# A change to a kernel

A Trainium2 kernel in raw Bass. Each change is traced through the code before it is run; then its result is given, and at the end why.

## The inputs

From the reference program:

~~~python
D_MODEL = 1024
BATCH = 1
SEQ = 1024
DEPTH = 1
CHUNK = 64
ATTN_HEAD_DIM = 64
ATTN_HEADS = (D_MODEL // 2) // ATTN_HEAD_DIM
ATTN_WIDTH = ATTN_HEADS * ATTN_HEAD_DIM
LEFT_CHUNKS = 8
BAND_CHUNKS = LEFT_CHUNKS + 1
REL_CLIP = 128
DN_HEAD_DIM = 128
DN_HEADS = (D_MODEL - ATTN_WIDTH) // DN_HEAD_DIM
DN_WIDTH = DN_HEADS * DN_HEAD_DIM
CONV_K = 4
FFN_HIDDEN = -(-8 * D_MODEL // (3 * 256)) * 256
IN_COLS = 3 * ATTN_WIDTH + 4 * DN_WIDTH + 2 * DN_HEADS
EPS = 1e-6
kernel_name = 'hymba_chunked_attn_gated_deltanet_block'
_drawn_inputs = setup_inputs
def setup_inputs(seed: int = 0) -> dict:
    key = jax.random.key(seed)
    ks = jax.random.split(key, 17)
    f32 = jnp.float32
    def nrm(k, shape, scale):
        return jax.random.normal(k, shape, f32) * scale
    def gain(k, n):
        return 1.0 + 0.01 * jax.random.normal(k, (DEPTH, n), f32)
    x = jax.random.normal(ks[0], (BATCH, SEQ, D_MODEL), f32)
    dt = jnp.exp(jax.random.uniform(ks[9], (DEPTH, DN_HEADS), f32, math.log(1e-3), math.log(1e-1)))
    return {
        'x': x,
        'norm_mix_g': gain(ks[1], D_MODEL),
        'w_in': nrm(ks[2], (DEPTH, D_MODEL, IN_COLS), D_MODEL ** -0.5),
        'attn_q_norm_g': gain(ks[3], ATTN_HEAD_DIM),
        'attn_k_norm_g': gain(ks[4], ATTN_HEAD_DIM),
        'rel_bias': nrm(ks[5], (DEPTH, 2 * REL_CLIP + 1, ATTN_HEADS), 0.1),
        'attn_out_norm_g': gain(ks[6], ATTN_WIDTH),
        'conv_w': nrm(ks[7], (DEPTH, CONV_K, 3 * DN_WIDTH), CONV_K ** -0.5),
        'a_log': jnp.log(jax.random.uniform(ks[8], (DEPTH, DN_HEADS), f32, 1.0, 16.0)),
        'dt_bias': dt + jnp.log(-jnp.expm1(-dt)),
        'dn_out_norm_g': gain(ks[10], DN_HEAD_DIM),
        'w_out': nrm(ks[11], (DEPTH, D_MODEL, D_MODEL), D_MODEL ** -0.5),
        'norm_ffn_g': gain(ks[12], D_MODEL),
        'w_gate': nrm(ks[13], (DEPTH, D_MODEL, FFN_HIDDEN), D_MODEL ** -0.5),
        'w_up': nrm(ks[14], (DEPTH, D_MODEL, FFN_HIDDEN), D_MODEL ** -0.5),
        'w_down': nrm(ks[15], (DEPTH, FFN_HIDDEN, D_MODEL), FFN_HIDDEN ** -0.5),
    }
def setup_inputs(seed=0):
    import zlib
    import numpy as np
    out = dict(_drawn_inputs(seed))
    spreads = {}
    factors = {'norm_mix_g': 4.31,
     'attn_q_norm_g': 7.999,
     'attn_k_norm_g': 8.0,
     'attn_out_norm_g': 64.0,
     'dn_out_norm_g': 31.357,
     'norm_ffn_g': 34.616,
     'rel_bias': 8.0}
    for name, (base, spread) in spreads.items():
        noise = np.random.default_rng([zlib.crc32(name.encode()), seed]).standard_normal(out[name].shape)
        drawn = base * np.exp(spread * noise) if base else spread * noise
        out[name] = __import__('jax').numpy.asarray(drawn.astype(out[name].dtype))
    for name, factor in factors.items():
        out[name] = (out[name] * factor).astype(out[name].dtype)
    return out
~~~

## The kernel

This version passes the check below. Parts that the changes do not touch are left out, as marked.

~~~python
from contextlib import ExitStack
import numpy as np
import concourse.bass as bass
from concourse import mybir
F32 = mybir.dt.float32
F32R = mybir.dt.float32r
ACT = mybir.ActivationFunctionType
ALU = mybir.AluOpType
ds = bass.ds
P = 128
T = 1024
D = 1024
NT = T // P
KT = D // P
HALF = 512
CHUNK = 64
DHA = 64
NHA = 8
# ... lines 19 to 26 left out
NF = FFN // P
# ... lines 28 to 31 left out
Q0, K0, V0, DQ0, DK0, DV0, Z0, NPROJ = 0, 4, 8, 12, 16, 20, 24, 28
U_GATES, U_TILE = 0, 1
U_OUT = U_TILE + NPROJ
N_UNITS = U_OUT + KT
# ... lines 36 to 39 left out
NPF = NF // 2
GATE, UP = 0, 1
ORDER = (1, 5, 7, 6, 2, 3, 4)
FIRST_PAIR = ((0, 1), (1, 1), (0, 2), (1, 2), (0, 5), (1, 5), (0, 7), (1, 7), (0, 6), (1, 6), (0, 3), (1, 3), (0, 4), (1, 4))
# ... lines 44 to 51 stand in the diff
DOWN_RAW_AT = {1: 0, 2: 2, 3: 3}
DOWN_ORDER = (1, 6, 2, 5, 7, 3, 4)
# ... lines 54 to 59 stand in the diff
             {"v_sum": 1, "u_sum": 2, "h11": 3, "c12": 4, "c22": 5, "h12": 6, "h22": 7, "c21": 8, "h21": 9,
              "sum_1": 10, "sum_3": 11, "sum_2": 12, "sum_4": 13})
# ... lines 62 to 64 left out
def dve_count(u, step, p):
    return len(DVE_STEPS[u]) * p + (DVE_STEPS if p else DVE_STEPS_0)[u][step]
S_DVE = {name: n + 1 for n, name in enumerate((
# ... lines 68 to 73 left out
def ge(eng, sem, value):
    if isinstance(value, int) and value <= 0:
        return
    eng.wait_ge(sem, value)
def at(t, per=1, plus=0):
    i, off = t
    return off * per + plus if i is None else i * (2 * per) + (off * per + plus)
def wait_apart(eng, sem, value, passed):
    if isinstance(value, int):
        ge(eng, sem, value)
    else:
# ... lines 85 to 91 stand in the diff
        def sem(name):
            return ctx.enter_context(nc.semaphore(name))
# ... lines 94 to 99 left out
        gq_col = sb("gq_col", [P, 1])
        gk_col = sb("gk_col", [P, 1])
# ... lines 102 to 117 left out
        def overlapped(*layouts):
            got = []
            for layout in layouts:
                with ExitStack() as stack:
                    got.append([sb(n, s, d, stack) for n, s, d in layout])
            return got
# ... lines 124 to 130 left out
        RAW, RAWG = raw_l[0], rawg_l[0]
        (split_l, hb_l) = overlapped([("SPLIT", [P, 2, 2, D], F32R)], [("HB", [P, 8, HALF], F32)])
        ctx.enter_context(nc.sbuf_tensor("region_split", [P, 4 * D], F32))
        SPLIT, HB = split_l[0], hb_l[0]
# ... lines 135 to 142 left out
        with ExitStack() as stack:
            HT = sb("HT", [P, 2, KT, T], F32R, stack)
# ... lines 145 to 151 stand in the diff
        DG, DB, KS, EX, DD, BR, PP, WT, VNEW, OSQ, ORS, STATE, NL, KB, VBD, IN, QD, KD, UT, TT = dna
# ... lines 153 to 165 stand in the diff
        PROJ = proj_l[0]
        LO, X2, HI, gain_ffn_bc, FXN, FJUNK = late_l
# ... lines 168 to 176 stand in the diff
        JUNK = PROJ[:, 16, :]
        EXT = PROJ[:, 15, :]
        ones, ones_pair = PROJ[:, 14, 0:P], PROJ[:, 14, P:2 * P]
# ... lines 180 to 182 left out
        ps = ctx.enter_context(nc.psum_tensor("ps", [P, 8, HALF], F32))
# ... lines 184 to 191 left out
        raw_in = [sem("raw_in0"), sem("raw_in1")]
        hi_done, split_done, unit_used = sem("hi_done"), sem("split_done"), sem("unit_used")
        nrm = {w: {n: sem(f"norm_{w}_{n}") for n in
# ... lines 195 to 199 left out
        def bank_pair(slot, base=0):
            b = base + 2 * slot
            return ps[:, b:b + 2, :]
        def unit_dma(sp, j, slot):
            sp.dma_start(RAW[:, slot, :], units[j, :, :] if isinstance(j, int)
                         else units[ds(j, 1), :, :].rearrange("u p n -> (u p) n")).then_inc(raw_in[slot], 16)
        def unit_split(pool, slot, turn, used, j, dst=None):
# ... lines 207 to 242 left out
        def columns_unit(pe, slot, bank, right, first=0, end=T):
# ... lines 244 to 254 left out
        def row_products(pe, bank, left, unit, first=True, last=True):
# ... lines 256 to 268 left out
        G = {n: sem("gate_" + n) for n in ("in", "act", "dve", "cum")}
        S = {n: sem("dn_" + n) for n in
             ("diag", "ks", "rows", "ex", "br", "exl", "sub", "pre", "dec", "qd", "gram", "in", "db", "nl", "turned",
              "kb", "kd", "vb", "u_masked", "u_first", "u_turned", "t_first", "wt_mm", "wt",
              "new_mm", "new", "out_mm", "kv_mm", "st", "osq", "osum", "oln", "ors", "of", "mixed")}
# ... lines 274 to 283 stand in the diff
            nt = min(qb + 1, BAND)
            return qb, s, nt, qb + 1 - nt
        def heads(bank):
# ... lines 287 to 299 left out
        def proj_banks(j):
            return PROJ[:, ds(j, 1), :].rearrange("p a (b c) -> p (a b) c", c=HALF)
        def out_bank(t):
            return 2 * t if t < 4 else 2 * (t % 2)
# ... lines 304 to 310 stand in the diff
                        ("s32", 0), ("add", 7), ("scale", 7)]
# ... lines 312 to 316 left out
        with nc.Block() as block:
            def down_load(sp, q):
                x, p = DOWN[q]
                i = DOWN_ORDER[x]
                s = q % RAWS
                if q >= RAWS:
# ... lines 323 to 336 stand in the diff
                    sp.dma_start(XIN[:, m, :], x[m * P:(m + 1) * P, :]).then_inc(x_in[m], 16)
                    if m == 1:
                        unit_dma(sp, 0, 0)
                    if m == 3:
                        unit_dma(sp, 1, 1)
                for half in range(2):
                    sp.dma_start(gq_col[half * 64:(half + 1) * 64, :], gain_q).then_inc(small_in, 16)
                    sp.dma_start(gk_col[half * 64:(half + 1) * 64, :], gain_k).then_inc(small_in, 16)
                sp.dma_start(gdn_col[:, :], gain_dn).then_inc(small_in, 16)
                sp.dma_start(gain_att_col[:, :], gain_att).then_inc(small_in, 16)
# ... lines 347 to 356 stand in the diff
                sp.wait_ge(S["qd"], NT)
# ... lines 358 to 360 left out
                for j in range(2 * ((U_OUT + 3) // 2), N_UNITS):
# ... lines 362 to 368 stand in the diff
                        F["kept_a" if t < 4 else "kept_b" if t < 6 else "raw_d_free"], 16)
# ... lines 370 to 394 stand in the diff
                        for t in range(NT):
                            sp.dma_start((XRA if t < 4 else XRB)[:, t % 4, :], kept[t * P:(t + 1) * P, :]).then_inc(R["x_in"], 16)
                    down_load(sp, q)
# ... lines 398 to 407 left out
            def dn_pool(pool, t):
# ... lines 409 to 427 left out
                pool.tensor_tensor(UT[:, p, :, :], NL[:, p, :, :], over_heads(level_mask[:, 0, :]),
                                   ALU.mult).then_inc(S["u_masked"], 1)
                pool.wait_ge(S["u_masked"], at(t, 1, 1))
                pool.tensor_tensor(UT[:, p, :, :], UT[:, p, :, :], over_heads(ident[:, :]),
                                   ALU.add).then_inc(S["u_first"], 1)
                wait_apart(pool, S["out_mm"], at(t, 1, 1), passed_pool)
# ... lines 434 to 461 stand in the diff
            def down_b(q, part):
                s = q % SLOTS
                return S324[:, s // 4, part, s % 4, :]
# ... lines 465 to 471 left out
            def _(pool):
# ... lines 473 to 525 left out
                for k in range(2, KT):
# ... lines 527 to 532 left out
                    if k == 4:
# ... lines 534 to 565 stand in the diff
                                       ALU.subtract).then_inc(R["b_lo"], 1)
# ... lines 567 to 658 left out
            def s1_act(act, m):
                act.wait_ge(F["s_dve"], S_DVE[f"s1_{m}"])
                act.activation(HI[:, 0:4, m * P:(m + 1) * P], X2[:, m - 4, HALF:T].rearrange("p (k c) -> p k c", c=P),
                               ACT.Copy).then_inc(F["s_act"], 1)
            def s_act(act, k, two):
                act.wait_ge(F["s_dve"], S_DVE[f"s{(3, 2, 4)[k]}_{two}"])
# ... lines 665 to 678 stand in the diff
                if i == 1:
                    act.wait_ge(F["prod"], n + 1)
                    if p:
                        act.wait_ge(B[u]["dve"], dve_count(u, "c21", p - 1))
                    act.activation((UV0, UV1)[u][:, 0, :], bank, ACT.Copy).then_inc(B[u]["act"], 1)
                if i == 5:
                    act.wait_ge(F["prod"], n + 1)
                    if p:
                        act.wait_ge(B[u]["dve"], dve_count(u, "c22", p - 1))
# ... lines 688 to 703 stand in the diff
                product_act(act, n)
            def down_act(act, q):
                x, p = DOWN[q]
                if q >= SLOTS:
# ... lines 708 to 714 stand in the diff
                act.activation(down_b(q, 0), RAB[:, q % RAWS, 1, :], ACT.Copy).then_inc(R["hi"], 1)
            def block_passed(eng, q):
                x, p = DOWN[q]
                if p == NPF - 1:
                    eng.wait_ge(R["done"], 4 * (x + 1))
# ... lines 720 to 726 left out
            def _(act):
# ... lines 728 to 772 left out
                def dn_qk_tile(t):
                    conv_tile(act, t, proj_tile(at(t)), lambda: side_scale(act, back(t, 1), back(t, 5), 1))
# ... lines 775 to 784 stand in the diff
                                   scale=taps[:, j - DQ0, CONV - 1:CONV]).then_inc(conv_first, 1)
                    if j == DV0:
                        side_scale(act, (None, DV0 - 1), (None, DV0 - 5), 1)
# ... lines 788 to 854 left out
                for step, m in FFN_NORM_ACT:
# ... lines 856 to 864 left out
                    else:
                        weight_cast(act, m)
# ... lines 867 to 885 stand in the diff
                down_act(act, 0)
                step_act(act, NPROD - 3)
# ... lines 888 to 912 left out
            def conv_taps(dve, t):
                dve.wait_ge(conv_first, at(t, 1, 1 - DQ0))
                for d in range(1, CONV):
                    y = PROJ[:, ds(at(t), 1), d:T].rearrange("p a c -> p (a c)")
                    if d > 1:
                        dve.wait_ge(conv_tap, at(t, 2, d - 1 - 2 * DQ0))
                    dve.scalar_tensor_tensor(
# ... lines 920 to 925 stand in the diff
                ge(dve, S["in"], at(t))
                dve.tensor_tensor(DD[:, :, :], heads(4), over_cols(tile_cols(gcum, at(t))),
                                  ALU.subtract).then_inc(S["sub"], 1)
# ... lines 929 to 1003 left out
            def part_dve(dve, m):
                dve.wait_ge(nrm["ffn"]["hi"], m + 1)
                bank = ps[:, 5 + 2 * (m % 2), :]
                dve.tensor_tensor(X2[:, m - 4, HALF:T], bank, X2[:, m - 4, 0:HALF], ALU.add).then_inc(F["s_dve"], 1)
# ... lines 1008 to 1021 left out
                dve.tensor_tensor(w, a_part(0, 0, two), w, ALU.subtract).then_inc(F["s_dve"], 1)
                dve.wait_ge(F["s_dve"], S_DVE[f"s3half_{two}"])
                dve.tensor_tensor(w, w, a_part(1, 0, two), ALU.add).then_inc(F["s_dve"], 1)
# ... lines 1025 to 1027 left out
                dve.tensor_tensor(w, w, a_part(0, 0, two), ALU.subtract).then_inc(F["s_dve"], 1)
                dve.wait_ge(F["s_dve"], S_DVE[f"s2half_{two}"])
                dve.tensor_tensor(w, w, a_part(1, 0, two), ALU.subtract).then_inc(F["s_dve"], 1)
# ... lines 1031 to 1033 left out
                dve.tensor_tensor(w, a_part(0, 4, two), w, ALU.subtract).then_inc(F["s_dve"], 1)
                dve.wait_ge(F["s_dve"], S_DVE[f"s4half_{two}"])
                dve.tensor_tensor(w, w, a_part(1, 4, two), ALU.add).then_inc(F["s_dve"], 1)
# ... lines 1037 to 1040 left out
            def product_dve(dve, n):
                p, u, i = PRODUCTS[n]
                bank = ps[:, 4 * u + BANK_AT[i], :]
                U, V = (UV0, UV1)[u][:, 0, :], (UV0, UV1)[u][:, 1, :]
                if i == 7:
                    dve.wait_ge(F["prod"], n + 1)
                    dve.wait_ge(B[u]["act"], act_count(u, "v", p))
                    dve.tensor_tensor(V, bank, V, ALU.add).then_inc(B[u]["dve"], 1)
                if i == 6:
                    dve.wait_ge(F["prod"], n + 1)
                    dve.wait_ge(B[u]["act"], act_count(u, "u", p))
                    dve.tensor_tensor(U, bank, U, ALU.add).then_inc(B[u]["dve"], 1)
# ... lines 1053 to 1093 stand in the diff
                dve.wait_ge(F["down_t"], 4 * p + 1)
                dve.tensor_tensor(RAWD[:, 1, :], RAWD[:, 3, :], RAWD[:, 1, :], ALU.subtract).then_inc(F["down_t"], 1)
                dve.wait_ge(F["down_t"], 4 * p + 2)
                dve.tensor_tensor(RAWD[:, 3, :], RAWD[:, 3, :], RAWD[:, 0, :], ALU.subtract).then_inc(F["down_t"], 1)
                dve.wait_ge(F["down_t"], 4 * p + 3)
                dve.tensor_tensor(RAWD[:, 2, :], RAWD[:, 2, :], RAWD[:, 3, :], ALU.subtract).then_inc(F["down_t"], 1)
# ... lines 1100 to 1120 left out
            def _(dve):
# ... lines 1122 to 1153 left out
                dve.scalar_tensor_tensor(out=gstep[:, :, :], in0=gstep[:, :, :], scalar=-1.0,
                                         in1=alog_row[:, :].unsqueeze(1).to_broadcast([P, NT, NHD]),
                                         op0=ALU.mult, op1=ALU.mult).then_inc(G["dve"], 1)
                dve.tensor_scalar(gq_col[:, :], gq_col[:, :], float(DHA) ** -0.5, None, ALU.mult).then_inc(J["q_gain"], 1)
                dve.wait_ge(J["q_gain"], 1)
                def attention_qk(t, gain):
# ... lines 1160 to 1173 stand in the diff
                                        ).then_inc(G["dve"], 1)
                conv_taps(dve, (None, DQ0))
# ... lines 1176 to 1182 left out
                dve.scalar_tensor_tensor(out=nbeg[:, :, :], in0=nbeg[:, :, :], scalar=-1.0, in1=beta[:, :, :],
                                         op0=ALU.mult, op1=ALU.mult).then_inc(G["dve"], 1)
                side_split(dve, (None, DQ0), (None, DQ0 - 4))
                def dn_qk(t, scale, split=True):
                    conv_taps(dve, t)
# ... lines 1188 to 1198 stand in the diff
                        conv_taps(dve, (None, j))
                        side_back(dve, j - 1)
                side_back(dve, DV0 + 3)
# ... lines 1202 to 1204 left out
                with dve.Fori(0, NPAIR // 2) as i:
                    dve.tensor_copy(KA[:, 0, :], proj_tile(i * 2 + K0)).then_inc(J["q"], 1)
                    dve.tensor_copy(QB[:, 0, :], proj_tile(i * 2 + Q0)).then_inc(J["q"], 1)
                    for u in range(2 * NU + 3):
# ... lines 1209 to 1215 left out
                        if u < 2 * NU:
                            slot = u // NU
# ... lines 1218 to 1448 left out
            def dn_pe(pe, t, before, after):
# ... lines 1450 to 1463 left out
                for lv in range(1, LEVELS):
# ... lines 1465 to 1482 left out
                    for c in range(2):
# ... lines 1484 to 1488 left out
                        for h in range(2):
                            if lv < LEVELS - 1:
                                bank, left, right = 2 * c + 1, UT[:, p, 2 * c + h, :], PP[:, 2 * c + h, :]
                            else:
                                bank, left, right = 2 * c, PP[:, 2 * c + h, :], UT[:, p, 2 * c + h, :]
# ... lines 1494 to 1510 left out
            def left_block(i, part, k):
                if i in (3, 6, 7):
                    return S324[:, {7: 0, 6: 1, 3: 2}[i], part, k, :]
                t, cols = (HI, LO)[part], slice(0, HALF) if i in (1, 2) else slice(HALF, T)
                return t[:, k + (4 if i in (2, 4) else 0), cols]
            def product_pe(pe, n):
                p, u, i = PRODUCTS[n]
                bank = 4 * u + BANK_AT[i]
# ... lines 1519 to 1539 left out
                if i == 4:
                    pe.wait_ge(B[u]["dve"], dve_count(u, "v_sum", p))
# ... lines 1542 to 1548 stand in the diff
            def down_pe(pe, q):
                x, p = DOWN[q]
                i = DOWN_ORDER[x]
                bank = 4 if i in (6, 5, 3) else 0
# ... lines 1553 to 1699 left out
def kernel(x, norm_mix_g, w_in, attn_q_norm_g, attn_k_norm_g, rel_bias, attn_out_norm_g, conv_w, a_log, dt_bias,
# ... lines 1701 to 1721 left out
    args = {n: nc.dram_tensor(n, a.shape, F32, kind="ExternalInput").ap() for n, a in arrays.items()}
    bias_ext = nc.dram_tensor("bias_ext", (NHA, 6 * P), F32, kind="Internal").ap()
# ... lines 1724 to 1732 stand in the diff
~~~

## The check

Each version is built for the chip and then run in the instruction-level simulator with its race detector on. The run must end, and the outputs must be finite and agree with the reference within bounds. A version can fail by a data race, a semaphore race, a deadlock, NaN or inf, wrong values, a read of memory that it has not written, or a refusal by the build. The simulator fills memory that was never written with NaN and refuses most reads of bytes that still belong to an earlier tile.

## Change 1, to the kernel above

~~~diff
--- before.py
+++ after.py
@@ -44,8 +44,22 @@
 PRODUCTS = [(0, u, i) for u, i in FIRST_PAIR] + [(p, u, i) for p in range(1, NPF) for u in (GATE, UP) for i in ORDER]
 PLACE = {key: n for n, key in enumerate(PRODUCTS)}
 NPROD = len(PRODUCTS)
-RING = 4
-RAW_AT = {1: 0, 5: 0, 6: 0, 2: 1, 4: 1, 7: 2, 3: 3}
+RING, BLOCKS = 7, 8
+RAW_AT = {1: 0, 2: 1, 3: 3}
+SUM_AT = {5: 0, 4: 1, 7: 2, 6: 3}
+QUADS = [(p, u) for p in range(NPF) for u in range(2)]
+QUAD_BUFS, QUAD_LAG, DOWN_LAG = 3, 4, 15
+QUADS_OF = {}
+for _j in range(16):
+    for _n in range(2 if _j % 2 and _j < 12 else 1):
+        QUADS_OF.setdefault(_j, []).append(sum(map(len, QUADS_OF.values())))
+NQUAD = len(QUADS)
+def quad_count(k):
+    return 16 * (k // QUAD_BUFS + 1)
+def quads_before(slot):
+    return len(range(slot, NQUAD, QUAD_BUFS)) if slot < QUAD_BUFS else 0
+def block_count(n):
+    return 16 * (quads_before(n % RAWS) + n // RAWS + 1)
 BANK_AT = {1: 0, 2: 0, 6: 1, 5: 2, 3: 2, 7: 3, 4: 3}
 HID_AT = {1: 0, 2: 1, 4: 2, 5: 3, 6: 4, 7: 5, 3: 6}
 DOWN_AT = {5: 0, 7: 1, 4: 2, 6: 3}
@@ -54,6 +68,8 @@
 DOWN = [(x, p) for x in range(len(DOWN_ORDER)) for p in range(NPF)]
 NDOWN = len(DOWN)
 SLOTS, RAWS = 8, 4
+def down_in_count(q):
+    return 16 * (quads_before(q % RAWS) + len(range(q % RAWS, NPROD, RAWS)) + 2 * (q // RAWS + 1))
 ACT_STEPS = ({"u": 1, "v": 2, "g11": 3, "g12": 4, "g22": 5, "g21": 6}, {"u": 1, "v": 2})
 ACT_STEPS_0 = ({"u": 1, "g11": 2, "v": 3, "g12": 4, "g22": 5, "g21": 6}, {"u": 1, "v": 2})
 DVE_STEPS = ({"v_sum": 1, "u_sum": 2, "c12": 3, "c22": 4, "c21": 5},
@@ -85,7 +101,7 @@
         eng.wait_ge(sem, value)
         eng.sem_inc(passed, 1)
 def hymba_block(nc, x, units, gain_mix, gain_q, gain_k, bias_rev, gain_att, conv_w, a_log, dt_bias,
-                gain_dn, gain_ffn, w_gate, w_up, w_down, bias_ext, bias_rows, kept, hidden, down_t, out):
+                gain_dn, gain_ffn, w_gate, w_up, w_down, bias_ext, bias_rows, kept, hidden, down_t, sums, out):
     with ExitStack() as ctx:
         def sb(name, shape, dt=F32, stack=ctx):
             return stack.enter_context(nc.sbuf_tensor(name, shape, dt))
@@ -145,7 +161,7 @@
         (att, dna, outs, ffn1, ffn2) = overlapped(
             att_layout, dn_layout,
             [("WO", [P, KT - 2, 2, D], F32R)],
-            [("S324", [P, 3, 2, 4, HALF], F32R), ("WR", [P, RING, 2, HALF], F32R)],
+            [("S324", [P, 3, 2, 4, HALF], F32R), ("WR", [P, 4, 2, HALF], F32R)],
             [("pad_s", [P, 2, 2, 4, HALF], F32), ("UVD", [P, 2, 4, HALF], F32)])
         ctx.enter_context(nc.sbuf_tensor("region1", [P, 2 * KT * T], F32))
         _, QB, KA, VB, BIAS, SX, PT = att
@@ -153,13 +169,15 @@
         WO = outs[0]
         S324, WR = ffn1
         UVD = ffn2[1]
-        (proj_l, late_l, mix_l, sq_l, uv_l, rawu_l, xr_l) = overlapped(
+        (proj_l, late_l, mix_l, sq_l, uv_l, wx_l, hb1_l, rawu_l, xr_l) = overlapped(
             [("PROJ", [P, NPROJ, T], F32)],
             [("LO", [P, KT, T], F32R), ("X2", [P, NT, T], F32), ("HI", [P, KT, T], F32R), ("gain_ffn_bc", [P, T], F32),
              ("FXN", [P, 2, T], F32), ("FJUNK", [P, T], F32)],
             [("MIX", [P, KT, T], F32)],
             [("pad_sq", [P, DV0 + 2, T], F32), ("SQS", [P, 2, T], F32R)],
-            [("pad_uv", [P, 3 * KT + 1, T], F32), ("UV1", [P, 2, HALF], F32)],
+            [("pad_uv", [P, 3 * KT, T], F32), ("UV1", [P, 2, HALF], F32)],
+            [("pad_wx", [P, 3 * KT + 1, T], F32), ("WX", [P, RING - 4, 2, HALF], F32R)],
+            [("pad_hb", [P, KT, T], F32), ("HB1", [P, 8, HALF], F32)],
             [("pad_raw", [P, KT, T], F32), ("RAB", [P, RAWS, 2, HALF], F32), ("RAWU", [P, 4, HALF], F32),
              ("RAWD", [P, 4, HALF], F32)],
             [("pad_x", [P, 4, T], F32), ("XRA", [P, 4, T], F32), ("pad_y", [P, 12, T], F32), ("XRB", [P, 4, T], F32)])
@@ -168,9 +186,13 @@
         MIX = mix_l[0]
         SQS = sq_l[1]
         UV1 = uv_l[1]
+        WX, HB1 = wx_l[1], hb1_l[1]
         RAB, RAWU, RAWD = rawu_l[1:]
         XRA, XRB = xr_l[1], xr_l[3]
         ctx.enter_context(nc.sbuf_tensor("region2", [P, NPROJ * T], F32))
+        def quad(k):
+            b = 16 + 2 * (k % QUAD_BUFS)
+            return PROJ[:, b:b + 2, :].rearrange("p a (b c) -> p (a b) c", c=HALF)
         XIN = PROJ[:, 20:28, :]
         gain_mix_bc = PROJ[:, 19, :]
         XN = PROJ[:, 17:19, :]
@@ -274,10 +296,11 @@
         C = [{n: sem(f"dn_half{c}_{n}") for n in ("p_mm", "p", "t_mm", "t", "u_mm", "u")} for c in range(2)]
         mix_hi, mix_lo = sem("mix_hi"), sem("mix_lo")
         F = {n: sem("ffn_" + n) for n in
-             ("raw_d", "kept_a", "kept_b", "raw_d_free", "cast", "lo", "prod", "sum_g", "sum_u", "s_dve", "s_act", "h_out", "down_t")}
+             ("raw_d", "kept_a", "kept_b", "raw_d_free", "cast", "lo", "prod", "sums", "sums_out", "s_dve", "s_act", "down_t")}
+        h_out = [sem("ffn_h_out0"), sem("ffn_h_out1")]
         B = [{n: sem(f"ffn_{'gu'[u]}_{n}") for n in ("act", "dve")} for u in range(2)]
         R = {n: sem("down_" + n) for n in ("hi", "a_lo", "b_lo", "block", "done", "copied", "x", "x_in")}
-        ab_in = [sem(f"down_raw_in{i}") for i in range(RAWS)]
+        block_in = [sem(f"block_in{i}") for i in range(RAWS)]
         NU = 2 * NT
         def unit_of(w):
             qb, s = TILE_ORDER[w // 2], w % 2
@@ -304,7 +327,7 @@
         HTP = (HT[:, 0, :, :], HT[:, 1, :, :])
         FFN_NORM_ACT = [("stats", 0), ("stats", 1), ("stats", 2), ("stats", 3), ("hi", 0), ("hi", 1), ("stats", 4),
                         ("hi", 2), ("hi", 3), ("stats", 5), ("part", 4), ("cast", 0), ("part", 5), ("stats", 6), ("s1", 4),
-                        ("s1", 5), ("cast", 1), ("cast", 2), ("stats", 7)]
+                        ("s1", 5), ("cast", 1), ("cast", 2), ("cast", 3), ("stats", 7)]
         FFN_NORM_DVE = [("add", 0), ("add", 1), ("add", 2), ("add", 3), ("scale", 0), ("scale", 1), ("add", 4),
                         ("lo", 0), ("scale", 2), ("lo", 1), ("scale", 3), ("add", 5), ("lo", 2), ("scale", 4),
                         ("lo", 3), ("scale", 5), ("add", 6), ("part", 4), ("scale", 6), ("part", 5), ("s1", 4), ("s1", 5),
@@ -323,14 +346,40 @@
                     sp.wait_ge(R["a_lo"], q - RAWS + 1)
                     sp.wait_ge(R["b_lo"], q - RAWS + 1)
                 else:
-                    sp.wait_ge(F["s_dve"], S_DVE["s4lo_1"])
-                sp.wait_ge(F["h_out"], 16 * (p + 1))
-                sp.dma_start(RAB[:, s, 0, :], hidden[p, :, HID_AT[i], :]).then_inc(ab_in[s], 16)
+                    sp.wait_ge(F["cast"], NPROD)
+                    sp.wait_ge(h_out[1], 16 * (NPF // 2))
+                sp.wait_ge(h_out[p % 2], 16 * (p // 2 + 1))
+                sp.dma_start(RAB[:, s, 0, :], hidden[p, :, HID_AT[i], :]).then_inc(block_in[s], 16)
                 if i in DOWN_AT:
                     sp.wait_ge(F["raw_d_free"], 32 + 16 * (p + 1))
-                    sp.dma_start(RAB[:, s, 1, :], down_t[p, :, DOWN_AT[i], :]).then_inc(ab_in[s], 16)
+                    sp.dma_start(RAB[:, s, 1, :], down_t[p, :, DOWN_AT[i], :]).then_inc(block_in[s], 16)
                 else:
-                    sp.dma_start(RAB[:, s, 1, :], w_down[p, :, DOWN_RAW_AT[i], :]).then_inc(ab_in[s], 16)
+                    sp.dma_start(RAB[:, s, 1, :], w_down[p, :, DOWN_RAW_AT[i], :]).then_inc(block_in[s], 16)
+            def quad_load(sp, k):
+                p, u = QUADS[k]
+                sp.dma_start(quad(k), (w_gate, w_up)[u][p]).then_inc(block_in[k % QUAD_BUFS], 16)
+            def quad_store(sp, k):
+                p, u = QUADS[k]
+                sp.wait_ge(F["sums"], 3 * (k + 1))
+                sp.dma_start(sums[p, u], quad(k)).then_inc(F["sums_out"], 16)
+                if k + QUAD_BUFS < NQUAD:
+                    sp.wait_ge(F["sums_out"], 16 * (k + 1))
+                    quad_load(sp, k + QUAD_BUFS)
+            def block_load(sp, n):
+                p, u, i = PRODUCTS[n]
+                if n >= BLOCKS:
+                    sp.wait_ge(F["lo"], n - BLOCKS + 1)
+                if n >= RAWS:
+                    sp.wait_ge(F["cast"], n - RAWS + 1)
+                src = (w_gate, w_up)[u][p, :, RAW_AT[i], :] if i in RAW_AT else sums[p, u, :, SUM_AT[i], :]
+                sp.dma_start(raw_block(n), src).then_inc(block_in[n % RAWS], 16)
+            def raw_block(n):
+                return (RAWG, RAWU)[n % BLOCKS // 4][:, n % 4, :]
+            def weights(n):
+                s = n % RING
+                return WR[:, s, :, :] if s < 4 else WX[:, s - 4, :, :]
+            def hid(p):
+                return (HB, HB1)[p % 2]
             @block.sync
             def _(sp):
                 for m in range(NT):
@@ -347,10 +396,15 @@
                 sp.dma_start(taps[:, :, :], conv_w).then_inc(small_in, 16)
                 sp.dma_start(alog_row[:, :], a_log.partition_broadcast(P)).then_inc(small_in, 16)
                 sp.dma_start(dtb_row[:, :], dt_bias.partition_broadcast(P)).then_inc(small_in, 16)
-                with sp.Fori(1, (U_OUT + 3) // 2) as i:
-                    for slot in range(2):
-                        sp.wait_ge(split_done, i * 2 + (slot - 1))
-                        unit_dma(sp, i * 2 + slot, slot)
+                for j in range(2, 2 * ((U_OUT + 3) // 2)):
+                    sp.wait_ge(split_done, j - 1)
+                    unit_dma(sp, j, j % 2)
+                    if j == 3:
+                        sp.wait_ge(nrm["inp"]["turned"], NT)
+                        for k in range(QUAD_BUFS):
+                            quad_load(sp, k)
+                    for k in QUADS_OF.get(j - QUAD_LAG, ()):
+                        quad_store(sp, k)
                 sp.wait_ge(A["mix"], 4)
                 for m in range(4):
                     sp.dma_start(X2[:, m, :], x[m * P:(m + 1) * P, :]).then_inc(x_in[m], 16)
@@ -362,7 +416,9 @@
                     sp.wait_ge(split_done, j - 1)
                     unit_dma(sp, j, j % 2)
                 sp.wait_ge(split_done, N_UNITS)
-                sp.dma_start(RAWG[:, :, :], w_gate[0]).then_inc(raw_in[GATE], 16)
+                sp.wait_ge(F["sums_out"], 16 * NQUAD)
+                for n in range(4):
+                    block_load(sp, n)
                 for t in range(NT):
                     sp.wait_ge(rows_added, t + 1)
                     sp.dma_start(kept[t * P:(t + 1) * P, :], X2[:, t, :]).then_inc(
@@ -370,25 +426,26 @@
                     if t == 6:
                         sp.wait_ge(nrm["ffn"]["xn"], 6)
                         sp.wait_ge(F["kept_b"], 32)
-                        sp.dma_start(RAWU[:, :, :], w_up[0]).then_inc(raw_in[UP], 16)
-                for p in range(NPF):
-                    if p == 0:
-                        sp.wait_ge(nrm["ffn"]["xn"], NT)
-                    sp.wait_ge(F["raw_d_free"], 32 + 16 * p)
-                    sp.dma_start(RAWD[:, :, :], w_down[p]).then_inc(F["raw_d"], 16)
-                    if p + 1 < NPF:
-                        sp.wait_ge(F["lo"], PLACE[p, GATE, 4] + 1)
-                        sp.dma_start(RAWG[:, :, :], w_gate[p + 1]).then_inc(raw_in[GATE], 16)
-                    sp.wait_ge(F["down_t"], 4 * (p + 1))
-                    sp.dma_start(down_t[p], RAWD[:, :, :]).then_inc(F["raw_d_free"], 16)
-                    if p + 1 < NPF:
-                        sp.wait_ge(F["lo"], PLACE[p, UP, 4] + 1)
-                        sp.dma_start(RAWU[:, :, :], w_up[p + 1]).then_inc(raw_in[UP], 16)
-                    else:
-                        for q in range(SLOTS):
-                            down_load(sp, q)
-                    sp.wait_ge(B[UP]["dve"], dve_count(UP, "sum_4", p))
-                    sp.dma_start(hidden[p], HB[:, 0:7, :]).then_inc(F["h_out"], 16)
+                        for n in range(4, BLOCKS):
+                            block_load(sp, n)
+                sp.wait_ge(nrm["ffn"]["xn"], NT)
+                for n in range(BLOCKS, NPROD + DOWN_LAG):
+                    if n < NPROD:
+                        block_load(sp, n)
+                    for p in range(NPF):
+                        sums_at = PLACE[p, GATE, 2] if p else 5
+                        if n == max(sums_at + DOWN_LAG - 12, BLOCKS):
+                            sp.wait_ge(F["raw_d_free"], 32 + 16 * p)
+                            sp.dma_start(RAWD[:, :, :], w_down[p]).then_inc(F["raw_d"], 16)
+                        if n == sums_at + DOWN_LAG:
+                            sp.wait_ge(F["down_t"], 4 * (p + 1))
+                            sp.dma_start(down_t[p], RAWD[:, :, :]).then_inc(F["raw_d_free"], 16)
+                        if n == PLACE[p, UP, 4] + DOWN_LAG:
+                            if p == NPF - 1:
+                                for q in range(SLOTS):
+                                    down_load(sp, q)
+                            sp.wait_ge(B[UP]["dve"], dve_count(UP, "sum_4", p))
+                            sp.dma_start(hidden[p], hid(p)[:, 0:7, :]).then_inc(h_out[p % 2], 16)
                 for q in range(SLOTS, NDOWN):
                     if q == 16:
                         sp.wait_ge(F["prod"], NPROD)
@@ -434,28 +491,10 @@
                 wait_apart(pool, S["ex"], at(t, 1, 1), passed_pool)
                 pool.tensor_tensor(QD[:, p, :, :], PROJ[:, DQ0:DQ0 + NHD, tokens(t)], EX[:, :, :],
                                    ALU.mult).then_inc(S["qd"], 1)
-            def raw_block(u, k):
-                return (RAWG, RAWU)[u][:, k, :]
-            def weight_lo(pool, p, u, i):
-                n = PLACE[p, u, i]
+            def weight_lo(pool, n):
                 pool.wait_ge(F["cast"], n + 1)
-                pool.tensor_tensor(WR[:, n % RING, 1, :], raw_block(u, RAW_AT[i]), WR[:, n % RING, 0, :].bitcast(F32),
+                pool.tensor_tensor(weights(n)[:, 1, :], raw_block(n), weights(n)[:, 0, :].bitcast(F32),
                                    ALU.subtract).then_inc(F["lo"], 1)
-            def weight_sum_1(pool, p, u):
-                done = F["sum_u" if u else "sum_g"]
-                pool.wait_ge(F["lo"], PLACE[p, u, 1] + 1)
-                pool.tensor_tensor(raw_block(u, 0), raw_block(u, 2), raw_block(u, 0), ALU.subtract).then_inc(done, 1)
-                pool.wait_ge(done, 4 * p + 1)
-                pool.tensor_tensor(raw_block(u, 2), raw_block(u, 3), raw_block(u, 2), ALU.subtract).then_inc(done, 1)
-            def weight_sum_2(pool, p, u):
-                done = F["sum_u" if u else "sum_g"]
-                pool.wait_ge(F["lo"], PLACE[p, u, 5] + 1)
-                pool.tensor_tensor(raw_block(u, 0), raw_block(u, 3), raw_block(u, 0), ALU.subtract).then_inc(done, 1)
-            def weight_sum_3(pool, p, u):
-                done = F["sum_u" if u else "sum_g"]
-                pool.wait_ge(F["lo"], PLACE[p, u, 2] + 1)
-                pool.wait_ge(done, 4 * p + 3)
-                pool.tensor_tensor(raw_block(u, 1), raw_block(u, 1), raw_block(u, 0), ALU.subtract).then_inc(done, 1)
             def down_a(q, part):
                 s = q % SLOTS
                 return (HI, LO)[part][:, s % 4, (s // 4) * HALF:(s // 4 + 1) * HALF]
@@ -534,32 +573,8 @@
                         pool.wait_ge(S["mixed"], NT + FREE0)
                     j = U_OUT + k
                     unit_split(pool, j % 2, j // 2 + 1, 0, j + 1, WO[:, k - 2, :, :])
-                weight_lo(pool, 0, GATE, 1)
-                weight_sum_1(pool, 0, GATE)
-                weight_lo(pool, 0, UP, 1)
-                weight_sum_1(pool, 0, UP)
-                weight_lo(pool, 0, GATE, 2)
-                weight_lo(pool, 0, UP, 2)
-                weight_lo(pool, 0, GATE, 5)
-                weight_sum_2(pool, 0, GATE)
-                weight_lo(pool, 0, UP, 5)
-                weight_sum_2(pool, 0, UP)
-                weight_sum_3(pool, 0, GATE)
-                weight_sum_3(pool, 0, UP)
-                for i in (7, 6, 3, 4):
-                    weight_lo(pool, 0, GATE, i)
-                    weight_lo(pool, 0, UP, i)
-                for p in range(1, NPF):
-                    for u in (GATE, UP):
-                        weight_lo(pool, p, u, 1)
-                        weight_sum_1(pool, p, u)
-                        weight_lo(pool, p, u, 5)
-                        weight_sum_2(pool, p, u)
-                        for i in (7, 6, 2):
-                            weight_lo(pool, p, u, i)
-                        weight_sum_3(pool, p, u)
-                        for i in (3, 4):
-                            weight_lo(pool, p, u, i)
+                for n in range(NPROD):
+                    weight_lo(pool, n)
                 for q in range(NDOWN):
                     pool.wait_ge(R["hi"], 2 * q + 2)
                     pool.tensor_tensor(down_b(q, 1), RAB[:, q % RAWS, 1, :], down_b(q, 0).bitcast(F32),
@@ -665,14 +680,12 @@
                 act.wait_ge(unit_used, N_UNITS)
                 act.activation(s_part(k, 0, two), s_whole(k, two), ACT.Copy).then_inc(F["s_act"], 1)
             def weight_cast(act, n):
-                p, u, i = PRODUCTS[n]
                 if n >= RING:
                     act.wait_ge(F["prod"], n - RING + 1)
-                if i == 1:
-                    act.wait_ge(raw_in[u], 16 * ((N_UNITS + 1 - u) // 2 + p + 1))
-                if i in (5, 7, 6, 4):
-                    act.wait_ge(F["sum_u" if u else "sum_g"], 4 * p + (5, 7, 6, 4).index(i) + 1)
-                act.activation(WR[:, n % RING, 0, :], raw_block(u, RAW_AT[i]), ACT.Copy).then_inc(F["cast"], 1)
+                elif n >= 4:
+                    act.wait_ge(nrm["ffn"]["turned"], NT)
+                act.wait_ge(block_in[n % RAWS], block_count(n))
+                act.activation(weights(n)[:, 0, :], raw_block(n), ACT.Copy).then_inc(F["cast"], 1)
             def product_act(act, n):
                 p, u, i = PRODUCTS[n]
                 bank = ps[:, 4 * u + BANK_AT[i], :]
@@ -688,16 +701,16 @@
                     act.activation((UV0, UV1)[u][:, 1, :], bank, ACT.Copy).then_inc(B[u]["act"], 1)
                 if i == 2 and u == GATE:
                     act.wait_ge(F["prod"], n + 1)
-                    ge(act, F["h_out"], 16 * p)
-                    act.activation(HB[:, 0, :], bank, ACT.Silu).then_inc(B[GATE]["act"], 1)
+                    ge(act, h_out[p % 2], 16 * (p // 2))
+                    act.activation(hid(p)[:, 0, :], bank, ACT.Silu).then_inc(B[GATE]["act"], 1)
                 if i == 3 and u == GATE:
                     act.wait_ge(B[GATE]["dve"], dve_count(GATE, "c12", p))
-                    act.activation(HB[:, 1, :], HB[:, 1, :], ACT.Silu).then_inc(B[GATE]["act"], 1)
+                    act.activation(hid(p)[:, 1, :], hid(p)[:, 1, :], ACT.Silu).then_inc(B[GATE]["act"], 1)
                     act.wait_ge(B[GATE]["dve"], dve_count(GATE, "c22", p))
-                    act.activation(HB[:, 2, :], HB[:, 2, :], ACT.Silu).then_inc(B[GATE]["act"], 1)
+                    act.activation(hid(p)[:, 2, :], hid(p)[:, 2, :], ACT.Silu).then_inc(B[GATE]["act"], 1)
                 if i == 4 and u == GATE:
                     act.wait_ge(B[GATE]["dve"], dve_count(GATE, "c21", p))
-                    act.activation(HB[:, 7, :], HB[:, 7, :], ACT.Silu).then_inc(B[GATE]["act"], 1)
+                    act.activation(hid(p)[:, 7, :], hid(p)[:, 7, :], ACT.Silu).then_inc(B[GATE]["act"], 1)
             def step_act(act, n):
                 if n + RING - 1 < NPROD:
                     weight_cast(act, n + RING - 1)
@@ -708,7 +721,7 @@
                     block_passed(act, q - SLOTS)
                 else:
                     act.wait_ge(F["prod"], PLACE[NPF - 1, UP, (1 if q < 4 else 5)] + 1)
-                act.wait_ge(ab_in[q % RAWS], 32 * (q // RAWS + 1))
+                act.wait_ge(block_in[q % RAWS], down_in_count(q))
                 act.activation(down_a(q, 0), RAB[:, q % RAWS, 0, :], ACT.Copy).then_inc(R["hi"], 1)
                 if q < SLOTS:
                     act.wait_ge(F["prod"], PLACE[NPF - 1, UP, (7 if q < 4 else 6)] + 1)
@@ -775,10 +788,10 @@
                     conv_square(act, t)
                 conv_tile(act, (None, DQ0), proj_tile(DQ0))
                 conv_square(act, (None, DQ0))
-                with act.Fori(DQ0 // 2, DQ0 // 2 + 3) as i:
-                    for off in (1, 2):
-                        dn_qk_tile((i, off))
-                dn_qk_tile((None, DV0 - 1))
+                for j in range(DQ0 + 1, DV0):
+                    if j == DK0:
+                        act.wait_ge(F["sums_out"], 16 * NQUAD)
+                    dn_qk_tile((None, j))
                 for j in range(DV0, DV0 + 4):
                     act.wait_ge(unit_used, U_TILE + j + 1)
                     act.activation(proj_banks(j), bank_pair(slot_of((None, j)), 4), ACT.Copy,
@@ -867,19 +880,27 @@
                 s_act(act, 0, 0)
                 s_act(act, 1, 0)
                 part_act(act, 6)
-                step_act(act, 0)
+                product_act(act, 0)
                 s1_act(act, 6)
-                step_act(act, 1)
-                step_act(act, 2)
+                product_act(act, 1)
+                product_act(act, 2)
                 part_act(act, 7)
                 s1_act(act, 7)
-                step_act(act, 3)
+                weight_cast(act, 4)
+                weight_cast(act, 5)
+                product_act(act, 3)
                 s_act(act, 0, 1)
-                step_act(act, 4)
+                weight_cast(act, 6)
+                product_act(act, 4)
                 s_act(act, 1, 1)
-                step_act(act, 5)
+                weight_cast(act, 7)
+                product_act(act, 5)
                 s_act(act, 2, 0)
                 s_act(act, 2, 1)
+                weight_cast(act, 8)
+                weight_cast(act, 9)
+                weight_cast(act, 10)
+                weight_cast(act, 11)
                 for n in range(6, NPROD - 4):
                     step_act(act, n)
                 step_act(act, NPROD - 4)
@@ -920,6 +941,15 @@
                         out=y, in0=bank_pair(slot_of(t), 4).rearrange("p b c -> p (b c)")[:, 0:T - d],
                         scalar=taps[:, ds(at(t, 1, -DQ0), 1), CONV - 1 - d], in1=y,
                         op0=ALU.mult, op1=ALU.add).then_inc(conv_tap if d < CONV - 1 else banks_free, 1)
+            def weight_sums(dve, j):
+                for k in QUADS_OF.get(j, ()):
+                    b = quad(k)
+                    dve.wait_ge(block_in[k % QUAD_BUFS], quad_count(k))
+                    dve.tensor_tensor(b[:, 0:3:2, :], b[:, 2:4, :], b[:, 0:3:2, :], ALU.subtract).then_inc(F["sums"], 1)
+                    dve.wait_ge(F["sums"], 3 * k + 1)
+                    dve.tensor_tensor(b[:, 3, :], b[:, 3, :], b[:, 0, :], ALU.subtract).then_inc(F["sums"], 1)
+                    dve.wait_ge(F["sums"], 3 * k + 2)
+                    dve.tensor_tensor(b[:, 1, :], b[:, 1, :], b[:, 3, :], ALU.subtract).then_inc(F["sums"], 1)
             def dn_dve_sub(dve, t):
                 dve.wait_ge(S["ex"], at(t, 1, 1))
                 ge(dve, S["kd"], at(t, 4))
@@ -1053,41 +1083,41 @@
                 if i == 2 and u == UP:
                     dve.wait_ge(F["prod"], n + 1)
                     dve.wait_ge(B[GATE]["act"], act_count(GATE, "g11", p))
-                    dve.tensor_tensor(HB[:, 0, :], bank, HB[:, 0, :], ALU.mult).then_inc(B[UP]["dve"], 1)
+                    dve.tensor_tensor(hid(p)[:, 0, :], bank, hid(p)[:, 0, :], ALU.mult).then_inc(B[UP]["dve"], 1)
                 if i == 3:
                     dve.wait_ge(F["prod"], n + 1)
                     dve.wait_ge(B[u]["dve"], dve_count(u, "u_sum", p))
                     if u == GATE:
-                        ge(dve, F["h_out"], 16 * p)
-                    dve.tensor_tensor(HB[:, 3 if u else 1, :], bank, U, ALU.add).then_inc(B[u]["dve"], 1)
+                        ge(dve, h_out[p % 2], 16 * (p // 2))
+                    dve.tensor_tensor(hid(p)[:, 3 if u else 1, :], bank, U, ALU.add).then_inc(B[u]["dve"], 1)
                     dve.wait_ge(B[u]["dve"], dve_count(u, "v_sum", p))
-                    dve.tensor_tensor(HB[:, 4 if u else 2, :], V, U, ALU.add).then_inc(B[u]["dve"], 1)
+                    dve.tensor_tensor(hid(p)[:, 4 if u else 2, :], V, U, ALU.add).then_inc(B[u]["dve"], 1)
                     if u == UP:
                         dve.wait_ge(B[GATE]["act"], act_count(GATE, "g12", p))
                         dve.wait_ge(B[UP]["dve"], dve_count(UP, "c12", p))
-                        dve.tensor_tensor(HB[:, 1, :], HB[:, 3, :], HB[:, 1, :], ALU.mult).then_inc(B[UP]["dve"], 1)
+                        dve.tensor_tensor(hid(p)[:, 1, :], hid(p)[:, 3, :], hid(p)[:, 1, :], ALU.mult).then_inc(B[UP]["dve"], 1)
                         dve.wait_ge(B[GATE]["act"], act_count(GATE, "g22", p))
                         dve.wait_ge(B[UP]["dve"], dve_count(UP, "c22", p))
-                        dve.tensor_tensor(HB[:, 2, :], HB[:, 4, :], HB[:, 2, :], ALU.mult).then_inc(B[UP]["dve"], 1)
+                        dve.tensor_tensor(hid(p)[:, 2, :], hid(p)[:, 4, :], hid(p)[:, 2, :], ALU.mult).then_inc(B[UP]["dve"], 1)
                 if i == 4:
                     dve.wait_ge(F["prod"], n + 1)
-                    dve.tensor_tensor(HB[:, 5 if u else 7, :], bank, U, ALU.add).then_inc(B[u]["dve"], 1)
+                    dve.tensor_tensor(hid(p)[:, 5 if u else 7, :], bank, U, ALU.add).then_inc(B[u]["dve"], 1)
                     if u == UP:
                         dve.wait_ge(B[GATE]["act"], act_count(GATE, "g21", p))
                         dve.wait_ge(B[UP]["dve"], dve_count(UP, "c21", p))
-                        dve.tensor_tensor(HB[:, 7, :], HB[:, 5, :], HB[:, 7, :], ALU.mult).then_inc(B[UP]["dve"], 1)
+                        dve.tensor_tensor(hid(p)[:, 7, :], hid(p)[:, 5, :], hid(p)[:, 7, :], ALU.mult).then_inc(B[UP]["dve"], 1)
                         hidden_sums(dve, p)
             def hidden_sums(dve, p):
                 dve.wait_ge(B[UP]["dve"], dve_count(UP, "h21", p))
                 dve.wait_ge(B[UP]["dve"], dve_count(UP, "h22", p))
-                dve.tensor_tensor(HB[:, 3, :], HB[:, 7, :], HB[:, 2, :], ALU.add).then_inc(B[UP]["dve"], 1)
+                dve.tensor_tensor(hid(p)[:, 3, :], hid(p)[:, 7, :], hid(p)[:, 2, :], ALU.add).then_inc(B[UP]["dve"], 1)
                 dve.wait_ge(B[UP]["dve"], dve_count(UP, "h11", p))
-                dve.tensor_tensor(HB[:, 5, :], HB[:, 0, :], HB[:, 7, :], ALU.subtract).then_inc(B[UP]["dve"], 1)
+                dve.tensor_tensor(hid(p)[:, 5, :], hid(p)[:, 0, :], hid(p)[:, 7, :], ALU.subtract).then_inc(B[UP]["dve"], 1)
                 dve.wait_ge(B[UP]["dve"], dve_count(UP, "sum_1", p))
-                dve.tensor_tensor(HB[:, 4, :], HB[:, 3, :], HB[:, 0, :], ALU.subtract).then_inc(B[UP]["dve"], 1)
+                dve.tensor_tensor(hid(p)[:, 4, :], hid(p)[:, 3, :], hid(p)[:, 0, :], ALU.subtract).then_inc(B[UP]["dve"], 1)
                 dve.wait_ge(B[UP]["dve"], dve_count(UP, "h12", p))
                 dve.wait_ge(B[UP]["dve"], dve_count(UP, "sum_2", p))
-                dve.tensor_tensor(HB[:, 6, :], HB[:, 1, :], HB[:, 4, :], ALU.subtract).then_inc(B[UP]["dve"], 1)
+                dve.tensor_tensor(hid(p)[:, 6, :], hid(p)[:, 1, :], hid(p)[:, 4, :], ALU.subtract).then_inc(B[UP]["dve"], 1)
             def down_sums(dve, p):
                 dve.wait_ge(F["raw_d"], 16 * (p + 1))
                 dve.tensor_tensor(RAWD[:, 0, :], RAWD[:, 1, :], RAWD[:, 0, :], ALU.subtract).then_inc(F["down_t"], 1)
@@ -1160,14 +1190,14 @@
                     side_split(dve, t, t)
                     side_norm(dve, back(t, 1), back(t, 1), gain[:, 0:1])
                 side_split(dve, (None, 0), (None, 0))
-                with dve.Fori(0, 2) as i:
-                    for off in (1, 2):
-                        attention_qk((i, off), gq_col)
-                for j in range(K0 + 1, V0):
-                    attention_qk((None, j), gk_col)
+                weight_sums(dve, 0)
+                for j in range(Q0 + 1, V0):
+                    attention_qk((None, j), gq_col if j <= K0 else gk_col)
+                    weight_sums(dve, j)
                 side_norm(dve, (None, V0 - 1), (None, V0 - 1), gk_col[:, 0:1])
                 for j in range(V0, V0 + 4):
                     side_back(dve, j)
+                    weight_sums(dve, j)
                     if j == V0:
                         dve.wait_ge(G["cum"], 1)
                         dve.tensor_copy(gcum[:, :, :], ps[:, 3, 0:NT * NHD].rearrange("p (m c) -> p m c", c=NHD)
@@ -1188,11 +1218,10 @@
                     side_norm(dve, back(t, 1), back(t, 5), scale)
                     if split:
                         side_split(dve, t, back(t, 4))
-                with dve.Fori(DQ0 // 2, DQ0 // 2 + 2) as i:
-                    for off in (1, 2):
-                        dn_qk((i, off), float(P) ** -0.5)
-                for j in range(DK0 + 1, DV0):
-                    dn_qk((None, j), 1.0)
+                weight_sums(dve, DQ0)
+                for j in range(DQ0 + 1, DV0):
+                    dn_qk((None, j), float(P) ** -0.5 if j <= DK0 else 1.0)
+                    weight_sums(dve, j)
                 dn_qk((None, DV0), 1.0, False)
                 for j in range(DV0, DV0 + 4):
                     if j > DV0:
@@ -1542,7 +1571,7 @@
                 for k in range(4):
                     for part in range(2):
                         for other in range(2 - part):
-                            mm = pe.matmul(ps[:, bank, :], WR[:, n % RING, part, k * P:(k + 1) * P], left_block(i, other, k),
+                            mm = pe.matmul(ps[:, bank, :], weights(n)[:, part, k * P:(k + 1) * P], left_block(i, other, k),
                                            start=(i in (1, 5, 6, 7) and k == 0 and part == 0 and other == 0),
                                            stop=(k == 3 and part == 1), skip_group_check=i in (2, 3, 4))
                 mm.then_inc(F["prod"], 1)
@@ -1724,9 +1753,10 @@
     bias_rows = nc.dram_tensor("bias_rows", (NPAIR, 2, P, KEYS), F32, kind="Internal").ap()
     kept = nc.dram_tensor("kept", (T, D), F32, kind="Internal").ap()
     hidden = nc.dram_tensor("hidden", (NPF, P, 7, HALF), F32, kind="Internal").ap()
+    sums = nc.dram_tensor("sums", (NPF, 2, P, 4, HALF), F32, kind="Internal").ap()
     down_t = nc.dram_tensor("down_t", (NPF, P, 4, HALF), F32, kind="Internal").ap()
     out = nc.dram_tensor("out", (T, D), F32, kind="ExternalOutput").ap()
-    hymba_block(nc, bias_ext=bias_ext, bias_rows=bias_rows, kept=kept, hidden=hidden, down_t=down_t,
+    hymba_block(nc, bias_ext=bias_ext, bias_rows=bias_rows, kept=kept, hidden=hidden, down_t=down_t, sums=sums,
                 out=out, **args)
     r = run_bass_kernel_spmd(nc, [arrays], core_ids=[0])
     return r.results[0]["out"].reshape(1, T, D)
~~~

### Trace

1. The hunks in order.
 - Constants: `RING, BLOCKS = 7, 8`, `RAW_AT`, `SUM_AT`, `QUADS`, `QUADS_OF` and the count helpers.
 - Layouts: `WR` keeps four slots; `WX` gives three more. `UV1` moves to PROJ tile 24; `WX` takes tiles 25-27 and `HB1` tiles 8-11. `quad(k)` uses tiles 16-21.
 - Semaphores: `sums`, `sums_out`, `h_out[2]` and `block_in[4]` replace `sum_g`, `sum_u`, `h_out` and `ab_in`.
 - SP: unrolled unit loads carrying quad loads and stores; one block at a time for the FFN; `down_load` waits changed.
 - Pool: the weight sums go, and `weight_lo` runs over n.
 - ACT: `weight_cast` waits, `hid(p)`, an unrolled DN loop with a `sums_out` wait, new cast order.
 - DVE: `weight_sums`, unrolled loops, `hid(p)`.
 - PE: `weights(n)`. DRAM: `sums`.

2. Constants. FFN_HIDDEN is 2816, so NF=22, NPF=11, NPROD=154, NQUAD=22. `QUADS_OF` gives one quad per j in 0..15, plus one more for odd j below 12: 16+6=22. So j=0:[0], 1:[1,2], 2:[3], 3:[4,5], 11:[16,17], 12:[18], 15:[21]. `quads_before` gives 8, 7, 7, 0.

3. Are the sums the old ones? `b[:, 0:3:2, :] = b[:, 2:4, :] - b[:, 0:3:2, :]` makes b0=b2-b0 and then b2=b3-b2. Row 2 is read for the first output row before the second row overwrites it. The Trainium skill says tensor_tensor has no two-port split mode, and fp32 runs at 1x, so the stream ascends. Next come b3=b3-b0 and b1=b1-b3. The removed Pool code made the same four values; the results for 5, 7, 6, 4 are now at rows 0, 2, 3, 1, as `SUM_AT` says. Products 1, 2, 3 read the untouched weights at rows 0, 1, 3. The values agree.

4. Quad memory. Tiles 16-21 held JUNK, XN, `gain_mix_bc` and two XIN tiles. SP issues the first loads after `sp.wait_ge(nrm["inp"]["turned"], NT)`, which comes after the statistics, normalisation and transposes of all eight tiles. The increment is on unprinted lines; the name fits the FFN use. SQS is at tiles 22-23, ones at 14 and EXT at 15, all outside. The next owner is DK tile 16, which ACT writes only after `act.wait_ge(F["sums_out"], 16 * NQUAD)`; tiles 17-21 follow in that queue.

5. Can that wait and SP lock each other? Quad 21 is summed by DVE after `dn_qk` 15 and stored at SP j=19, behind `split_done` 18, which is tile 16's unit. That split needs tile 14's SPLIT slot used by PE, and PE needs banks of tiles already past ACT. DVE's `dn_qk` 15 needs ACT only through tile 15, issued before the wait. No cycle there.

6. Quad cadence. `quad_store(0)` at j=4 waits `sums` 3 and then loads quad 3, needed at DVE step 2. Step 3 needs quads 4, 5, loaded at j=5 behind `split_done` 4 (tile 2). In general DVE step s+2 waits for SP step s+4, which needs tile s+1 split; DVE has by then done the `side_split` or `side_back` of tile s+2. At the end, 18 goes out at j=16 and brings in 21, needed at step 15. `unit_dma(j)` precedes the stores of each j. The chain advances.

7. `block_in` counts. Quads of one slot follow each other through `sums` and `sums_out`, so one DMA per slot is in flight. Stores 19-21 may overlap, but the only later wait is the full 352. Block n waits `cast` n-3, whose cast already waited for block n-4 on that semaphore. Down loads start after `cast` 154; slot totals are 39, 39, 38, 38 blocks plus quads, the value `down_in_count` uses, with both DMAs of a pair awaited together. No wait is met by a mixture.

8. Raw slots. Block n overwrites block n-8 after `F["lo"]` n-7; lo follows its cast, so both readers are done. RAWU is X2 tiles 4-5, loaded after `xn` 6 and `kept_b` 32. `block_load(7)` needs `cast` 4 while SP has not yet stored row tile 7; `("cast", 3)` was moved before `("stats", 7)`, and blocks 0-3 were loaded earlier. That closes the possible hang.

9. UV1 now lies on `gain_ffn_bc`, which normalising tile 7 still reads. ACT first writes UV1 in `product_act(act, 1)`. Does that follow the scale of tile 7? ACT issues `s1_act(act, 6)` just before, with `act.wait_ge(F["s_dve"], S_DVE["s1_6"])`. The DVE list ends with `("add", 7), ("scale", 7)` and holds only s1 4 and 5, so s1_6 comes later on the strict FIFO DVE, itself dependent on a later part step. Ordered.

10. WX overlays FXN and FJUNK. Casts 4-6 wait for `nrm["ffn"]["turned"]` NT, which comes after FJUNK's statistics. From n=7, `F["prod"]` n-6 guards the slot's PE reader, and Pool's lo is guarded through the cast. Casts issued: 0-3, 4-5, 6, 7, 8-11, then 12 at step 6; none skipped.

11. ACT now has casts only to 7 before the two `s_act(2, …)` steps, one fewer than before. Block 8 needs `cast` 5, available after cast 4, so RAWD's first load at n=8 is reachable. Products 6 and 7 are castable. A DVE wait on product 8 before s4 would hang, but those DVE lines are left out; ACT evacuates product 6 only after s4.

12. HB1 covers X2 tiles 0-3 and later RAB. Its first write is p=1, after product 18; p=0's i=3 products, which need all of S324 slot 2, precede that on PE. RAB waits `h_out[1]` at 80, the five odd stores, the last at n=154 against down loads at n=168. p=10 uses HB. For p, `h_out[p%2]` at 16*(p//2) means store p-2 has landed.

13. SP in the FFN. RAWD loads fall at n=8, 21, 35, 147; stores at 20, 33, 47, 159; each load waits for the previous store. Hidden stores fall at 28 and so on to 168, the last n. ACT's `h_out` wait at product 14p+4 needs SP only at n=14p, whose block needs `cast` 14p-3, long issued.

14. Unrolled loops. DVE covers 1-4 with gq and 5-7 with gk; DN covers 13-16 scaled and 17-19 with 1.0; ACT covers 13-19. All match the loops they replace.

15. Weighing: no printed line leaves a race, hang or wrong value. The riskiest new access is UV1 over `gain_ffn_bc`, closed by the `s1_6` wait. The remaining doubt is the unprinted `turned` counter, the stepped slice and the DVE order. The forecast is a pass.

Verdict before the run: it passes the check (chance of passing: 80 in 100).

### Result

The version passed the check. It also gave the right result on a Trainium2 chip.

## Why change 1 passed

A near version deadlocked:

~~~text
DeadlockException: Deadlock detected!
simulate(): machine quiescent with 22 timeline(s) still parked — deadlock:
  core 0 I-10204: parked on SemWait { wait: SyncWait { sync_type: semaphore, id: 231, ant_name: Some("ffn_lo"), wait_mode: sem_ge_imm, wait_value: Some(23), wait_reg: None }, receive_overhead_ns: 12 }
  core 0 I-1569: parked on SemWait { wait: SyncWait { sync_type: semaphore, id: 230, ant_name: Some("ffn_cast"), wait_mode: sem_ge_imm, wait_value: Some(23), wait_reg: None }, receive_overhead_ns: 35 }
[cut]
~~~

From that version to this one:

~~~diff
--- before.py
+++ after.py
@@ -434,5 +434,5 @@
                         block_load(sp, n)
                     for p in range(NPF):
-                        sums_at = PLACE[p, GATE, 2] if p else 11
+                        sums_at = PLACE[p, GATE, 2] if p else 5
                         if n == max(sums_at + DOWN_LAG - 12, BLOCKS):
                             sp.wait_ge(F["raw_d_free"], 32 + 16 * p)
~~~

SP issues its FFN transfers in program order, and RAWD is one buffer. For p above 0, the load for `p` waits `sp.wait_ge(F["raw_d_free"], 32 + 16 * p)`, which only the store of `p - 1` satisfies. That store must therefore stand earlier in SP's own stream; this rule comes from the code.

In this version `sums_at` is 5 for p=0, so the load falls at n=8 (`max(8, BLOCKS)`) and the store at n=20. `PLACE[1, GATE, 2]` is 18, so the next load falls at n=21, just behind the store. Later loads fall at 14p+7 and the preceding stores at 14p+5.

With 11, the first store falls at n=26, while the load for p=1 still falls at n=21 and waits for `raw_d_free` 48. SP parks there, before `block_load(sp, 22)`. That matches the message: `ffn_cast` 23 is `weight_lo` for block 22, whose cast lacks its data. `ffn_lo` 23 is likely PE at product 22; the message names no engine. SP's own parked line is cut.

The simulator run and the chip result both show this version running to its end.

The trace in hindsight. Step 13 decided it: loads at 8, 21, 35 and 147 and stores at 20, 33, 47 and 159 recount correctly, and "each load waits for the previous store" is the wait that the near version can never meet. It did not remark that 20 before 21 is the narrow place.

Step 11 is false in "ACT evacuates product 6 only after s4": product 6 is (0, 7), which `product_dve` adds into V; `product_act` has no branch for i=7.

Step 4 (where `turned` is incremented), step 11 (DVE order around s4) and step 12 (last readers of X2 tiles 0-3) rested partly on left-out lines; the pass settles these as far as the simulator's checks go.

To carry over. When one in-order queue both stores a reused buffer and issues its next load behind that store's semaphore, compute the issue position of both for each trip. Check the first trip apart where it uses a special constant.
